# A change to a kernel

A Trainium2 kernel in Tile. Each change is traced through the code before it is run; then its result is given, and at the end why.

## The reference

~~~python
import math
import jax, jax.numpy as jnp
from jax import lax
import numpy as np
D_MODEL = 1024
BATCH = 1
SEQ = 1024
DEPTH = 1
GRID_W = 64
HEAD_DIM = 64
N_Q_HEADS = 8
N_KV_HEADS = 2
GQA_GROUP = N_Q_HEADS // N_KV_HEADS
ATTN_WIDTH = N_Q_HEADS * HEAD_DIM
KV_WIDTH = N_KV_HEADS * HEAD_DIM
Q_BLOCK = 128
AXIAL_DIM = HEAD_DIM // 2
ROPE_THETA = 10000.0
CHUNK = 128
N_GROUPS = 8
GMLP_WIDTH = 512
GROUP_DIM = GMLP_WIDTH // N_GROUPS
N_BRANCHES = 2
EPS = 1e-6
IN_SIZES = (ATTN_WIDTH, KV_WIDTH, KV_WIDTH, ATTN_WIDTH,
            GMLP_WIDTH, GMLP_WIDTH, GMLP_WIDTH, N_BRANCHES * D_MODEL)
IN_WIDTH = sum(IN_SIZES)
IN_SPLITS = tuple(int(s) for s in np.cumsum(IN_SIZES)[:-1])
kernel_name = "hybrid_gqa_axialrope_gmlp_gated_merge"
def rmsnorm(x, gain):
    x32 = x.astype(jnp.float32)
    y = x32 * lax.rsqrt(jnp.mean(x32 * x32, axis=-1, keepdims=True) + EPS)
    return (y * gain.astype(jnp.float32)).astype(x.dtype)
def layernorm(x, gain, bias):
    x32 = x.astype(jnp.float32)
    mu = jnp.mean(x32, axis=-1, keepdims=True)
    var = jnp.mean(jnp.square(x32 - mu), axis=-1, keepdims=True)
    y = (x32 - mu) * lax.rsqrt(var + EPS)
    return (y * gain.astype(jnp.float32) + bias.astype(jnp.float32)).astype(x.dtype)
def rope_half(x, ang):
    n = x.shape[-1] // 2
    x1, x2 = x[..., :n], x[..., n:]
    cos, sin = jnp.cos(ang).astype(x.dtype), jnp.sin(ang).astype(x.dtype)
    return jnp.concatenate([x1 * cos - x2 * sin, x1 * sin + x2 * cos], axis=-1)
def axial_rope(x, row_ang, col_ang):
    return jnp.concatenate([rope_half(x[..., :AXIAL_DIM], row_ang),
                            rope_half(x[..., AXIAL_DIM:], col_ang)], axis=-1)
def block_attention(q, k, v):
    B, S = q.shape[0], q.shape[1]
    n_blk = S // Q_BLOCK
    scale = 1.0 / math.sqrt(HEAD_DIM)
    qb = q.reshape(B, n_blk, Q_BLOCK, N_KV_HEADS, GQA_GROUP, HEAD_DIM).transpose(1, 0, 3, 4, 2, 5)
    kt = k.transpose(0, 2, 1, 3)
    vt = v.transpose(0, 2, 1, 3)
    def one_block(q_blk):
        s = jnp.einsum('bhgqd,bhkd->bhgqk', q_blk, kt).astype(jnp.float32) * scale
        p = jax.nn.softmax(s, axis=-1).astype(vt.dtype)
        return jnp.einsum('bhgqk,bhkd->bhgqd', p, vt)
    o = lax.map(one_block, qb)
    return o.transpose(1, 0, 4, 2, 3, 5).reshape(B, S, ATTN_WIDTH)
def hybrid_layer(x, norm_gain, w_in, q_gain, k_gain, w_proj_attn,
                 ln_v_gain, ln_v_bias, w_spatial, b_spatial, w_proj_gmlp,
                 b_merge, w_out):
    B, S, _ = x.shape
    rows = S // GRID_W
    h = rmsnorm(x, norm_gain)
    z = jnp.einsum('bsd,de->bse', h, w_in)
    q, k, v, gate_a, u_in, v_in, gate_b, g_merge = jnp.split(z, IN_SPLITS, axis=-1)
    row_idx = jnp.repeat(jnp.arange(rows, dtype=jnp.float32), GRID_W)
    col_idx = jnp.tile(jnp.arange(GRID_W, dtype=jnp.float32), rows)
    inv_freq = ROPE_THETA ** (-jnp.arange(0, AXIAL_DIM, 2, dtype=jnp.float32) / AXIAL_DIM)
    row_ang = (row_idx[:, None] * inv_freq)[:, None, :]
    col_ang = (col_idx[:, None] * inv_freq)[:, None, :]
    q = axial_rope(rmsnorm(q.reshape(B, S, N_Q_HEADS, HEAD_DIM), q_gain), row_ang, col_ang)
    k = axial_rope(rmsnorm(k.reshape(B, S, N_KV_HEADS, HEAD_DIM), k_gain), row_ang, col_ang)
    v = v.reshape(B, S, N_KV_HEADS, HEAD_DIM)
    attn = block_attention(q, k, v) * jax.nn.silu(gate_a)
    y_a = jnp.einsum('bse,ed->bsd', attn, w_proj_attn)
    u = jax.nn.gelu(u_in)
    vv = layernorm(jax.nn.gelu(v_in), ln_v_gain, ln_v_bias)
    vv = vv.reshape(B, S // CHUNK, CHUNK, N_GROUPS, GROUP_DIM)
    v_mix = jnp.einsum('gij,bcjgd->bcigd', w_spatial, vv) + b_spatial.T[:, :, None]
    gm = u * v_mix.reshape(B, S, GMLP_WIDTH) * jax.nn.silu(gate_b)
    y_b = jnp.einsum('bse,ed->bsd', gm, w_proj_gmlp)
    g = jax.nn.sigmoid(g_merge.reshape(B, S, N_BRANCHES, D_MODEL) + b_merge)
    y = g[:, :, 0, :] * y_a + g[:, :, 1, :] * y_b
    return x + jnp.einsum('bsd,de->bse', y, w_out)
def setup_inputs(seed: int = 0) -> dict:
    key = jax.random.key(seed)
    ks = jax.random.split(key, 16)
    L = DEPTH
    nrm = lambda k, shape, fan: jax.random.normal(k, shape, jnp.float32) * (fan ** -0.5)
    return {
        "x": jax.random.normal(ks[0], (BATCH, SEQ, D_MODEL), jnp.float32),
        "norm_gain": 1.0 + 0.05 * jax.random.normal(ks[1], (L, D_MODEL), jnp.float32),
        "w_in": nrm(ks[2], (L, D_MODEL, IN_WIDTH), D_MODEL),
        "q_gain": 1.0 + 0.05 * jax.random.normal(ks[3], (L, HEAD_DIM), jnp.float32),
        "k_gain": 1.0 + 0.05 * jax.random.normal(ks[4], (L, HEAD_DIM), jnp.float32),
        "w_proj_attn": nrm(ks[5], (L, ATTN_WIDTH, D_MODEL), ATTN_WIDTH),
        "ln_v_gain": 1.0 + 0.05 * jax.random.normal(ks[6], (L, GMLP_WIDTH), jnp.float32),
        "ln_v_bias": 0.02 * jax.random.normal(ks[7], (L, GMLP_WIDTH), jnp.float32),
        "w_spatial": nrm(ks[8], (L, N_GROUPS, CHUNK, CHUNK), CHUNK),
        "b_spatial": 1.0 + 0.05 * jax.random.normal(ks[9], (L, N_GROUPS, CHUNK), jnp.float32),
        "w_proj_gmlp": nrm(ks[10], (L, GMLP_WIDTH, D_MODEL), GMLP_WIDTH),
        "b_merge": 0.02 * jax.random.normal(ks[11], (L, N_BRANCHES, D_MODEL), jnp.float32),
        "w_out": nrm(ks[12], (L, D_MODEL, D_MODEL), D_MODEL),
        "final_gain": 1.0 + 0.05 * jax.random.normal(ks[13], (D_MODEL,), jnp.float32),
    }
def reference(x, norm_gain, w_in, q_gain, k_gain, w_proj_attn, ln_v_gain, ln_v_bias,
              w_spatial, b_spatial, w_proj_gmlp, b_merge, w_out, final_gain):
    for l in range(DEPTH):
        x = hybrid_layer(x, norm_gain[l], w_in[l], q_gain[l], k_gain[l], w_proj_attn[l],
                         ln_v_gain[l], ln_v_bias[l], w_spatial[l], b_spatial[l],
                         w_proj_gmlp[l], b_merge[l], w_out[l])
    return rmsnorm(x, final_gain)
_drawn_inputs = setup_inputs
def setup_inputs(seed=0):
    import zlib
    import numpy as np
    out = dict(_drawn_inputs(seed))
    spreads = {}
    factors = {'q_gain': 8.0,
     'k_gain': 8.0,
     'w_proj_attn': 3.203,
     'ln_v_gain': 5.473,
     'ln_v_bias': 29.435,
     'b_spatial': 5.721,
     'b_merge': 8.0}
    for name, (base, spread) in spreads.items():
        noise = np.random.default_rng([zlib.crc32(name.encode()), seed]).standard_normal(out[name].shape)
        drawn = base * np.exp(spread * noise) if base else spread * noise
        out[name] = __import__('jax').numpy.asarray(drawn.astype(out[name].dtype))
    for name, factor in factors.items():
        out[name] = (out[name] * factor).astype(out[name].dtype)
    return out
~~~

## The kernel

This version passes the check below.

~~~python
import math
from contextlib import ExitStack
import concourse.bass as bass
import concourse.tile as tile
from concourse import mybir
from concourse.masks import make_identity
from concourse._compat import with_exitstack
F32 = mybir.dt.float32
F32R = mybir.dt.float32r
F16 = mybir.dt.float16
AF = mybir.ActivationFunctionType
ALU = mybir.AluOpType
AX = mybir.AxisListType
P = 128
NT = 8
D = 1024
EPS = 1e-6
PSCALE = 32768.0
VSCALE = 16384.0
QKMAX = 32768.0
GELU_C = math.sqrt(2.0 / math.pi)
W_VIN, W_Q, W_KV, W_TR, W_PROJ, W_OUT = 0, 4, 8, 10, 38, 46
C_GAIN, C_BM, C_LNG, C_LNB, C_BSP, C_QG, C_QGS, C_KG, C_KGS, C_COS, C_SIN, C_END = (
    0, 8, 24, 28, 32, 544, 608, 672, 736, 800, 1312, 1824)
@with_exitstack
def hybrid_block_kernel(
    ctx: ExitStack,
    tc: tile.TileContext,
    x: bass.AP,
    xT: bass.AP,
    wall: bass.AP,
    cst: bass.AP,
    fgr: bass.AP,
    wsp: bass.AP,
    out: bass.AP,
):
    nc = tc.nc
    act, dve, pool, pe = nc.scalar, nc.vector, nc.gpsimd, nc.tensor
    sb = ctx.enter_context(tc.tile_pool(name="sb", bufs=1))
    ps = ctx.enter_context(tc.tile_pool(name="ps", bufs=1, space=bass.MemoryType.PSUM))
    NWARM = 10
    NWE = (act, act)
    NWL = (dve, dve)
    BUFS = {"xh": 8, "xl": 8, "T16": 4, "vS": 1, "P": 2, "p16": 2, "og": 2, "rB": 1, "gg": 6}
    def t4(tag, name, dt=F32, shape=(P, 1024)):
        return sb.tile(list(shape), dt, tag=tag, bufs=BUFS[tag], name=name)
    def t2(name, dt=F32):
        return sb.tile([P, 512], dt, tag="t2", bufs=4, name=name)
    def t8(tag, bufs, name, dt=F32R):
        return sb.tile([P, 2, 1024], dt, tag=tag, bufs=bufs, name=name)
    def junk(name):
        return ps_o(name)
    def small(name, n=1):
        return sb.tile([P, n], F32, tag=f"sm{n}", bufs=8 if n == 1 else 3, name=name)
    def const(shape, name, dt=F32):
        return sb.tile(shape, dt, tag=name, bufs=1, name=name)
    def ps_s(name):
        return ps.tile([P, 1024], F32, tag="S", bufs=3, name=name)
    def ps_o(name):
        return ps.tile([P, 512], F32, tag="o", bufs=1, name=name)
    def ps_z(name):
        return ps.tile([P, 512], F32, tag="z", bufs=1, name=name)
    def ps_oz(i, name):
        return (ps_z if i % 2 else ps_o)(name)
    def H(h):
        return slice(512 * h, 512 * h + 512)
    def C(c):
        return slice(128 * c, 128 * c + 128)
    def heads(ap):
        return ap.rearrange("p (h d) -> p h d", d=64)
    mhalf = const([P, 16], "mhalf")
    dve.memset(mhalf, -0.5)
    mscale = const([P, 1], "mscale")
    dve.memset(mscale, 2.0 ** -28)
    warm = const([P, 1], "warm")
    act.activation(warm, mhalf[:, 0:1], AF.Exp)
    cs = const([P, C_BSP], "cs")
    gain = cs[:, C_GAIN:C_GAIN + 8]
    ident = t2("ident")[:, 0:P]
    make_identity(nc, ident)
    identr = const([P, P], "identr", F32R)
    dve.tensor_copy(identr, ident)
    kT8 = sb.tile([P, 8, 1024], F16, tag="kT", bufs=1, name="kT8")
    kT, identh = kT8[:, 0:4, :], kT8[:, 4, 0:P]
    dve.tensor_copy(identh, ident)
    ones = t2("ones")[:, 0:P]
    dve.memset(ones, 1.0)
    def hi_part(eng, hi, raw):
        if eng is pool:
            pool.tensor_scalar(out=hi, in0=raw, scalar1=1.0, scalar2=1.0, op0=ALU.mult, op1=ALU.mult)
        elif eng is act:
            act.copy(hi, raw)
        else:
            dve.tensor_copy(hi, raw)
    def split(hi, lo, raw, eng, eng_lo=dve):
        hi_part(eng, hi, raw)
        eng_lo.tensor_tensor(out=lo, in0=raw, in1=hi if hi.dtype == F16 else hi.bitcast(F32), op=ALU.subtract)
    def load_w(i, half, tag="wraw", bufs=4):
        raw = sb.tile([P, 512], F32, tag=tag, bufs=bufs, name=f"wraw{i}{half}")
        nc.sync.dma_start(out=raw, in_=wall[i, :, H(half)])
        return raw
    def stream_w(i, half, eng=pool, eng_lo=dve):
        raw = load_w(i, half)
        hi = sb.tile([P, 512], F32R, tag="wh", bufs=3, name=f"wh{i}{half}")
        lo = sb.tile([P, 512], F32R, tag="wl", bufs=3, name=f"wl{i}{half}")
        split(hi, lo, raw, eng, eng_lo)
        return hi, lo
    def power_rstd(dst, ssq, n, inv):
        dve.tensor_scalar(out=dst, in0=ssq, scalar1=inv, scalar2=EPS, op0=ALU.mult, op1=ALU.add)
        pool.tensor_tensor(out=dst, in0=dst, in1=mhalf[:, 0:n], op=ALU.pow)
    warmp = ps_z("warmp")
    for i in range(NWARM):
        pe.matmul(warmp[:, 0:P], ones, ones, start=True, stop=True)
    xh, xl = [], []
    def first_w(j):
        nc.sync.dma_start(out=wr[:, 256 * j:256 * j + 256], in_=wall[W_KV, :, 256 * j:256 * j + 256])
    def load_x(dt):
        raw = t4("T16", f"xraw{dt}")
        hi = t4("xh", f"xh{dt}", F32R)
        lo = t4("xl", f"xl{dt}", F32R)
        cuts = [slice(0, 256), slice(256, 512), H(1)] if dt == 0 else [H(0), H(1)] if dt < 3 else [slice(0, 1024)]
        for i, r in enumerate(cuts):
            nc.sync.dma_start(out=raw[:, r], in_=xT[C(dt), r])
            if dt == 0 and i == 0:
                nc.scalar.dma_start(out=cs, in_=cst[:, 0:C_BSP])
            if dt == 0 and i != 1:
                first_w(i // 2)
        for r in cuts:
            act.activation(hi[:, r], raw[:, r], AF.Copy, scale=gain[:, dt:dt + 1])
            dve.scalar_tensor_tensor(out=lo[:, r], in0=raw[:, r], scalar=gain[:, dt:dt + 1], in1=hi[:, r].bitcast(F32),
                                     op0=ALU.mult, op1=ALU.subtract)
        xh.append(hi)
        xl.append(lo)
        return raw
    ssx = const([P, NT], "ssx")
    def add_square(tt):
        xn = t4("og", f"xn{tt}")
        nc.sync.dma_start(out=xn, in_=x[C(tt), :])
        act.activation(xn, xn, AF.Square, accum_out=ssx[:, tt:tt + 1])
    def mm3(o, ah, al, bh, bl, start, stop):
        pe.matmul(o, ah, bh, start=start, stop=False)
        pe.matmul(o, ah, bl, start=False, stop=False)
        pe.matmul(o, al, bh, start=False, stop=stop)
    kvs = [ps_s(f"kv{b}") for b in range(2)]
    kvb = [s[:, H(h)] for s in kvs for h in range(2)]
    for i in range(4):
        for j in range(2):
            dt = 2 * i + j
            if dt == 0:
                wh = sb.tile([P, 512], F32R, tag="wh", bufs=3, name="whk0")
                wl = sb.tile([P, 512], F32R, tag="wl", bufs=3, name="wlk0")
                wr = sb.tile([P, 512], F32, tag="wraw", bufs=4, name="wrawk0")
            raw = load_x(dt)
            if i == 0:
                r = slice(256 * j, 256 * j + 256)
                split(wh[:, r], wl[:, r], wr[:, r], act)
            elif j == 0:
                wh, wl = stream_w(W_KV + i // 2, i % 2, act)
            r = slice(256 * j, 256 * j + 256)
            for tt in range(NT):
                o = kvb[tt // 2][:, 256 * (tt % 2):256 * (tt % 2) + 256]
                mm3(o, xh[dt][:, C(tt)], xl[dt][:, C(tt)], wh[:, r], wl[:, r],
                    dt == 0 and tt % 2 == 0, dt == 7 and tt % 2 == 1)
    kn = t4("T16", "kn")
    vn = t4("T16", "vn")
    for b in range(4):
        src = kvb[b].rearrange("p (t e) -> p t e", e=256)
        r = slice(256 * b, 256 * b + 256)
        act.copy(kn[:, r].rearrange("p (t e) -> p t e", e=128), src[:, :, 0:128])
        dve.tensor_copy(vn[:, r].rearrange("p (t e) -> p t e", e=128), src[:, :, 128:256])
    def nat_weights(first, dts, between=None):
        ws = []
        for dt in dts:
            raw = load_w(first + dt // 2, dt % 2)
            if dt % 2 == 0:
                hi = t4("P" if dt < 4 else "p16", f"nh{first}{dt}", F32R)
            if dt % 4 == 0:
                lo = t8("ptr", 2, f"nl{first}{dt}")
            l = lo[:, dt % 4 // 2, H(dt % 2)]
            split(hi[:, H(dt % 2)], l, raw, NWE[dt % 2], NWL[dt % 2])
            ws.append((hi[:, H(dt % 2)], l))
            if between is not None:
                between(dt)
        return ws
    def nat_group(name, g, ws):
        sp = ps_s(f"{name}{g}")
        for dt in range(8):
            for k in range(2):
                c = C(2 * g + k)
                mm3(sp[:, H(k)], xh[dt][:, c], xl[dt][:, c], ws[dt][0], ws[dt][1], dt == 0, dt == 7)
        return sp
    wv = nat_weights(W_VIN, range(8), add_square)
    ssp = ps_z("ssx")
    gsq = small("gsq")
    gs = const([P, NT], "gs")
    act.activation(gs, gain, AF.Square, accum_out=gsq)
    pe.matmul(ssp[:, 16:17], ones, gsq, start=True, stop=True)
    gsc = const([P, 6], "gsc")
    dve.tensor_scalar(out=gsc[:, 0:1], in0=ssp[:, 16:17], scalar1=2.0 ** -16, scalar2=1e-30, op0=ALU.mult, op1=ALU.add)
    pool.tensor_tensor(out=gsc[:, 0:1], in0=gsc[:, 0:1], in1=mhalf[:, 0:1], op=ALU.pow)
    dve.reciprocal(gsc[:, 1:2], gsc[:, 0:1])
    dve.tensor_scalar(out=gs, in0=gain, scalar1=gsc[:, 0:1], scalar2=None, op0=ALU.mult)
    rstd = const([P, NT], "rstd")
    power_rstd(rstd, ssx, NT, 1.0 / D)
    bmh = const([P, 16], "bmh")
    dve.tensor_scalar(out=bmh, in0=cs[:, C_BM:C_BM + 16], scalar1=0.5, scalar2=None, op0=ALU.mult)
    rstdh = const([P, NT], "rstdh")
    dve.tensor_scalar(out=rstdh, in0=rstd, scalar1=0.5, scalar2=None, op0=ALU.mult)
    rsq = const([P, NT], "rsq")
    dve.tensor_tensor(out=rsq, in0=rstd, in1=rstd, op=ALU.mult)
    wsh = t4("og", "wsh", F32R)
    wsl = t4("og", "wsl", F32R)
    wsr = []
    for h in range(2):
        raw = sb.tile([P, 512], F32, tag="wraw", bufs=4, name=f"wspr{h}")
        wsr.append(raw)
        nc.sync.dma_start(out=raw, in_=wsp[:, H(h)])
        split(wsh[:, H(h)], wsl[:, H(h)], raw, act)
    bsp = t2("bsp")
    nc.sync.dma_start(out=bsp, in_=cst[:, C_BSP:C_BSP + 512])
    bterm = sb.tile([P, 4, 128], F32, tag="wraw", bufs=4, name="bterm")
    for h in range(2):
        pt = ps_o(f"wsum{h}")
        pe.matmul(pt, ones, wsr[h], start=True, stop=True)
        for t in (2 * h, 2 * h + 1):
            for g2 in range(2):
                rows = slice(64 * g2, 64 * g2 + 64)
                dve.scalar_tensor_tensor(
                    out=bterm[rows, t, :], in0=pt[rows, C(2 * (t % 2) + g2)], scalar=cs[rows, C_LNB + t:C_LNB + t + 1],
                    in1=bsp[rows, C(t)], op0=ALU.mult, op1=ALU.add)
    def gelu_of_half(w, t):
        act.activation(t, w, AF.Square, scale=2.0)
        dve.scalar_tensor_tensor(out=t, in0=t, scalar=1.0 / 0.044715, in1=w, op0=ALU.add, op1=ALU.mult)
        act.activation(t, t, AF.Tanh, scale=2.0 * GELU_C * 0.044715)
        dve.scalar_tensor_tensor(out=t, in0=t, scalar=1.0, in1=w, op0=ALU.add, op1=ALU.mult)
    def v_post(c, w):
        g = t2(f"vg{c}")
        gelu_of_half(w, g)
        st = small(f"st{c}", 6)
        dve.bn_stats(st, g)
        mv = small(f"mv{c}", 2)
        dve.bn_aggr(mv, st)
        rs = small(f"rs{c}")
        power_rstd(rs, mv[:, 1:2], 1, 1.0)
        dve.tensor_scalar(out=g, in0=g, scalar1=mv[:, 0:1], scalar2=rs, op0=ALU.subtract, op1=ALU.mult)
        vh = sb.tile([P, 512], F32R, tag="wh", bufs=3, name=f"vh{c}")
        vl = sb.tile([P, 512], F32R, tag="wl", bufs=3, name=f"vl{c}")
        split(vh, vl, g, act)
        return vh, vl
    def spatial(c, vhl):
        vh, vl = vhl
        pt = ps_s(f"sp{c}")
        for t in range(4):
            r = slice(256 * t, 256 * t + 256)
            mm3(pt[:, r], vh[:, C(t)], vl[:, C(t)], wsh[:, r], wsl[:, r], True, True)
        p3 = pt.rearrange("p (k i) -> p k i", k=4)
        for g2 in range(2):
            rows = slice(64 * g2, 64 * g2 + 64)
            act.copy(vm[rows, :, C(c)], p3[rows, :, C(g2)])
    def head_norm(src, tmp, t0, n, name):
        act.activation(tmp, src, AF.Square)
        f = small(name, 16)
        f3 = f.rearrange("p (t h) -> p t h", t=n)
        bc = [P, n, 16 // n]
        dve.tensor_reduce(out=f, in_=heads(tmp), axis=AX.X, op=ALU.add)
        dve.tensor_tensor(out=f3, in0=f3, in1=rsq[:, t0:t0 + n, None].broadcast_to(bc), op=ALU.mult)
        power_rstd(f, f, 16, 1.0 / 64)
        dve.tensor_tensor(out=f3, in0=f3, in1=rstd[:, t0:t0 + n, None].broadcast_to(bc), op=ALU.mult)
        dve.tensor_tensor(out=heads(src), in0=heads(src), in1=f[:, :, None].broadcast_to([P, 16, 64]), op=ALU.mult)
    def rope(src, tmp, A, B, n, nh):
        for k in range(n if nh > 2 else nh):
            def pick(ap, shared):
                v = ap.rearrange("p (t h a b c) -> p t h a b c", t=n, h=nh, a=2, b=2)
                return v[:, k] if nh > 2 else v[:, :, k]
            s5, t5 = pick(src, False), pick(tmp, False)
            b5 = B.rearrange("p t (a b c) -> p t a b c", a=2, b=2)
            b5 = b5[:, k:k + 1] if nh > 2 else b5
            for b in range(2):
                dve.tensor_tensor(out=t5[:, :, :, b, :], in0=s5[:, :, :, 1 - b, :],
                                   in1=b5[:, :, :, b, :].broadcast_to([P, 8, 2, 16]), op=ALU.mult)
        s4 = src.rearrange("p (t h d) -> p t h d", t=n, h=nh)
        dve.tensor_tensor(out=s4, in0=s4, in1=A[:, :, None, :].broadcast_to([P, n, nh, 64]), op=ALU.mult)
        dve.tensor_tensor(out=src, in0=src, in1=tmp, op=ALU.add)
    def q_post(g, qst):
        tmp = t4(("rB", "rB", "T16", "T16")[g], f"qtmp{g}")
        head_norm(qst, tmp, 2 * g, 2, f"qf{g}")
        rope(qst, tmp, Aq[:, 2 * g:2 * g + 2], Bq[:, 2 * g:2 * g + 2], 2, 8)
        q4 = qst.rearrange("p (t h d) -> p t h d", h=8, d=64)
        for k in range(2):
            tt = 2 * g + k
            qs = t4("og", f"qs{tt}", F16).rearrange("p (h d) -> p h d", d=128)
            act.copy(qs[:, :, 0:64], q4[:, k])
            dve.tensor_tensor(out=qs[:, :, 64:128], in0=q4[:, k], in1=qs[:, :, 0:64], op=ALU.subtract)
            full = ps.tile([P, 2, 1024], F16, tag="S", bufs=3, name=f"qtp{tt}") if QTP[g] == "s" else None
            for hh in range(2):
                if full is not None:
                    pt = full[:, hh, 0:512]
                else:
                    pt = ps.tile([P, 512], F16, tag=QTP[g][hh], bufs=1, name=f"qtp{tt}{hh}")
                for h in range(4):
                    pe.transpose(pt[:, C(h)], qs[:, 4 * hh + h, :], identh)
                for i in range(2):
                    act.copy(qT[2 * hh + i][:, :, C(tt)],
                             pt[:, 256 * i:256 * i + 256].rearrange("p (h t) -> p h t", t=128))
    QTP = ("oz", "oo", "s", "s")
    vm = sb.tile([P, 4, 1024], F32, tag="vm", bufs=1, name="vm")
    vst = {}
    def v_group(g):
        sp = nat_group("v", g, wv)
        for k in range(2):
            c = 2 * g + k
            if c % 4 == 0:
                vst["t"] = t8("qT", 4, f"vst{c}", F32)
            vst[c] = vst["t"][:, c % 4 // 2, H(c % 2)]
            act.activation(vst[c], sp[:, H(k)], AF.Copy, scale=rstdh[:, c:c + 1])
    def v_finish(g):
        for c in (2 * g, 2 * g + 1):
            spatial(c, v_post(c, vst[c]))
    v_group(0)
    v_group(1)
    v_group(2)
    v_finish(0)
    v_group(3)
    v_finish(1)
    ktmp = t4("T16", "ktmp")
    rtk = t8("qT", 4, "rtk", F32)
    tq = t4("T16", "tabq")
    tabq = [tq[:, H(i)] for i in range(2)]
    nc.sync.dma_start(out=rtk[:, 0, :], in_=cst[:, C_COS:C_END])
    gq = t2("gq")
    nc.sync.dma_start(out=gq[:, 0:256], in_=cst[:, C_QG:C_QG + 256])
    gsz = gsc[:, 2:6]
    for i in range(2):
        dve.tensor_reduce(out=gsz[:, i:i + 1], in_=gq[:, 128 * i:128 * i + 64], axis=AX.X, op=ALU.max,
                          apply_absolute_value=True)
    dve.tensor_scalar(out=gsz[:, 2:3], in0=gsz[:, 0:1], scalar1=gsz[:, 1:2], scalar2=1e-30, op0=ALU.mult, op1=ALU.max)
    pool.tensor_tensor(out=gsz[:, 2:3], in0=gsz[:, 2:3], in1=mhalf[:, 0:1], op=ALU.pow)
    dve.tensor_scalar(out=gsz[:, 3:4], in0=gsz[:, 2:3], scalar1=QKMAX / math.sqrt(32.0), scalar2=1.0,
                      op0=ALU.mult, op1=ALU.min)
    dve.tensor_scalar(out=gsz[:, 2:3], in0=gsz[:, 2:3], scalar1=gsz[:, 3:4], scalar2=1.0 / math.sqrt(8.0),
                      op0=ALU.mult, op1=ALU.mult)
    for i in range(2):
        dve.tensor_scalar(out=gq[:, C(i)], in0=gq[:, C(i)], scalar1=gsz[:, 2:3], scalar2=gsz[:, 1 - i:2 - i],
                          op0=ALU.mult, op1=ALU.mult)
    for tab, o in (((rtk[:, 1, H(0)], rtk[:, 1, H(1)]), 128), (tabq, 0)):
        for half in range(2):
            dve.tensor_tensor(
                out=heads(tab[half]), in0=heads(rtk[:, 0, H(half)]),
                in1=gq[:, None, o + 64 * half:o + 64 * half + 64].broadcast_to([P, 8, 64]),
                op=ALU.mult)
    Aq, Bq = (heads(t) for t in tabq)
    Ak, Bk = (heads(rtk[:, 1, H(i)]) for i in range(2))
    vS = sb.tile([P, 8, 2, 128], F16, tag="vS", bufs=1, name="vS")
    v3 = vn.rearrange("p (t e) -> p t e", e=128)
    dve.tensor_tensor(out=v3, in0=v3, in1=rstd[:, :, None].broadcast_to([P, 8, 128]), op=ALU.mult)
    vscr = t2("vscr")
    vab, dgv, vinv = (vscr[:, C(i)] for i in range(3))
    e2 = vscr[:, 384:448]
    dve.tensor_reduce(out=vab, in_=vn.rearrange("p (t e) -> p e t", e=128), axis=AX.X, op=ALU.max,
                      apply_absolute_value=True)
    vmx = small("vmx")
    pt = ps_o("vabT")
    pe.transpose(pt[:, 0:P], vab, identr.bitcast(F32))
    dve.tensor_reduce(out=vmx, in_=pt[:, 0:P], axis=AX.X, op=ALU.max)
    dve.tensor_scalar(out=vmx, in0=vmx, scalar1=1e-30, scalar2=None, op0=ALU.max)
    dve.tensor_scalar(out=dgv, in0=identr.bitcast(F32), scalar1=vmx, scalar2=None, op0=ALU.mult)
    pt = ps_z("vmxB")
    pe.matmul(pt[:, 0:P], ones, dgv, start=True, stop=True)
    dve.reciprocal(vinv, pt[:, 0:P])
    dve.tensor_tensor(out=e2, in0=identr[:, 0:64].bitcast(F32), in1=identr[:, 64:128].bitcast(F32), op=ALU.add)
    dve.tensor_tensor(out=vab.rearrange("p (v d) -> p v d", v=2), in0=pt[:, 0:P].rearrange("p (v d) -> p v d", v=2),
                      in1=e2[:, None, :].broadcast_to([P, 2, 64]), op=ALU.mult)
    vsc = const([P, 2], "vsc")
    dve.tensor_reduce(out=vsc, in_=vab.rearrange("p (v d) -> p v d", v=2), axis=AX.X, op=ALU.add)
    dve.tensor_scalar(out=vsc, in0=vsc, scalar1=1.0 / (PSCALE * VSCALE), scalar2=None, op0=ALU.mult)
    dve.tensor_tensor(out=v3, in0=v3, in1=vinv[:, None, :].broadcast_to([P, 8, 128]), op=ALU.mult)
    v4 = vn.rearrange("p (t h d) -> p t h d", h=2, d=64)
    act.activation(vS[:, :, :, 0:64], v4, AF.Copy, scale=VSCALE)
    dve.scalar_tensor_tensor(out=vS[:, :, :, 64:128], in0=v4, scalar=VSCALE, in1=vS[:, :, :, 0:64],
                             op0=ALU.mult, op1=ALU.subtract)
    head_norm(kn, ktmp, 0, 8, "kf")
    rope(kn, ktmp, Ak, Bk, 8, 2)
    k16 = t4("T16", "k16", F16, (P, 2048))
    khl = [k16[:, 0:1024], k16[:, 1024:2048]]
    split(khl[0], khl[1], kn, act)
    for t2k in range(4):
        pt = ps.tile([P, 512], F16, tag="oz"[t2k % 2], bufs=1, name=f"ktp{t2k}")
        for s in range(2):
            for k in range(2):
                pe.transpose(pt[:, C(2 * s + k)], khl[s][:, C(2 * t2k + k)], identh)
        p3 = pt.rearrange("p (s k) -> p s k", s=2)
        for v in range(2):
            for half in range(2):
                dst = kT[64 * half:64 * half + 64, 2 * v:2 * v + 2, 256 * t2k:256 * t2k + 256]
                src = p3[64 * v:64 * v + 64]
                if half == v:
                    dve.tensor_copy(dst, src)
                else:
                    act.copy(dst, src)
    wq = nat_weights(W_Q, range(8))
    qsts = {}
    def q_group(g):
        sp = nat_group("q", g, wq)
        qsts[g] = t4("T16", f"qst{g}")
        act.copy(qsts[g], sp)
    q_group(0)
    v_finish(2)
    q_group(1)
    v_finish(3)
    qT2 = [sb.tile([P, 2, 2, 1024], F16, tag="qT", bufs=4, name=f"qT{i}") for i in range(2)]
    qT = [qT2[j // 2][:, j % 2] for j in range(4)]
    q_post(0, qsts[0])
    q_group(2)
    q_post(1, qsts[1])
    q_group(3)
    rB = t4("rB", "rB")
    for hh in range(2):
        dg = t2(f"dg{hh}")
        for k in range(4):
            tt = 4 * hh + k
            dve.tensor_scalar(out=dg[:, C(k)], in0=identr.bitcast(F32), scalar1=rstdh[:, tt:tt + 1], scalar2=None, op0=ALU.mult)
        if hh == 0:
            rp = ps_s("rb")
        pe.matmul(rp[:, H(hh)], ones, dg, start=True, stop=True)
    act.copy(rB, rp)
    for t in range(4):
        m3 = vm[:, t, :].rearrange("p (c i) -> p c i", i=128)
        dve.scalar_tensor_tensor(out=m3, in0=m3, scalar=cs[:, C_LNG + t:C_LNG + t + 1],
                                 in1=bterm[:, t:t + 1, :].broadcast_to([P, 8, 128]),
                                 op0=ALU.mult, op1=ALU.add)
    def z_mm(o, ws, h, dts=range(8)):
        for dt in dts:
            wh, wl = ws[dt // 4]
            pe.matmul(o, wh[:, C(dt % 4)], xh[dt][:, H(h)], start=(dt == 0), stop=False)
            pe.matmul(o, wh[:, C(dt % 4)], xl[dt][:, H(h)], start=False, stop=False)
            pe.matmul(o, wl[:, C(dt % 4)], xh[dt][:, H(h)], start=False, stop=(dt == 7))
    def silu2(zp, h, name):
        w = t2(f"{name}w")
        dve.tensor_tensor(out=w, in0=zp, in1=rB[:, H(h)], op=ALU.mult)
        t = t2(f"{name}t")
        act.activation(t, w, AF.Tanh)
        dve.scalar_tensor_tensor(out=t, in0=t, scalar=1.0, in1=w, op0=ALU.add, op1=ALU.mult)
        return t
    FB = (ps_z,)
    nfill = []
    def fill_bank(name):
        nfill.append(name)
        return FB[len(nfill) - 1](name) if len(nfill) <= len(FB) else ps_z(name)
    def fill_u(et, h, ws):
        zp = fill_bank(f"u{et}{h}")
        z_mm(zp, ws, h)
        w = t2(f"uw{et}{h}")
        dve.tensor_tensor(out=w, in0=zp, in1=rB[:, H(h)], op=ALU.mult)
        t = t2(f"ut{et}{h}")
        gelu_of_half(w, t)
        pool.tensor_tensor(out=vm[:, et, H(h)], in0=vm[:, et, H(h)], in1=t, op=ALU.mult)
    def fill_b(et, h, ws):
        zp = fill_bank(f"gb{et}{h}")
        z_mm(zp, ws, h)
        t = silu2(zp, h, f"gb{et}{h}")
        pool.tensor_tensor(out=vm[:, et, H(h)], in0=vm[:, et, H(h)], in1=t, op=ALU.mult)
    og, gat = {}, {}
    def fill_a(et, h, ws):
        zp = fill_bank(f"ga{et}{h}")
        z_mm(zp, ws, h)
        t = silu2(zp, h, f"ga{et}{h}")
        if et % 2 == 0 and h == 0:
            w = t8("qT", 4, f"gat{et}", F32)
            for i in range(2):
                gat[et // 2, i] = w[:, :, H(i)]
        dve.scalar_tensor_tensor(out=gat[et // 2, h][:, et % 2, :], in0=t, scalar=vsc[:, et // 2:et // 2 + 1],
                                 in1=og[et][:, H(h)], op0=ALU.mult, op1=ALU.mult)
    T16 = {}
    WENG = (act, pool)
    GSP = (act, act)
    GLO = (dve, dve, dve, dve)
    PTAG = ("T16", "P", "P")
    QTAG = ("T16", "p16", "p16")
    LATE = (1, 5)
    PMIN, QMIN = 12, 12
    def scores(j, qt, h):
        sp = ps_s(f"s{j}{qt}{h}")
        v = j // 2
        qs = qT[j][:, h, C(qt)]
        for hf in range(2):
            pe.matmul(sp[:, H(hf)], qs, kT[:, 2 * v, H(hf)], start=True, stop=False)
            pe.matmul(sp[:, H(hf)], qs, kT[:, 2 * v + 1, H(hf)], start=False, stop=True)
        nm = small(f"nm{j}{qt}{h}")
        dve.tensor_reduce(out=nm, in_=sp, axis=AX.X, op=ALU.max, negate=True)
        n = 16 * j + 2 * qt + h
        Pt = t4(PTAG[n % len(PTAG)] if n >= PMIN else "P", f"P{j}{qt}{h}")
        rsum = small(f"rsum{j}{qt}{h}")
        act.activation(Pt, sp, AF.Exp, bias=nm, accum_out=rsum)
        ri = small(f"ri{j}{qt}{h}")
        act.mul(ri, rsum, 1.0 / PSCALE)
        dve.reciprocal(ri, ri)
        p16 = t4(QTAG[n % len(QTAG)] if n >= QMIN else "p16", f"p16{j}{qt}{h}", F16, (P, 2048))
        hi, lo = p16[:, 0:1024], p16[:, 1024:2048]
        act.activation(hi, Pt, AF.Copy, scale=ri)
        dve.scalar_tensor_tensor(out=lo, in0=Pt, scalar=ri, in1=hi, op0=ALU.mult, op1=ALU.subtract)
        if h == 0:
            T16[j, qt] = sb.tile([P, 2, 16, 128], F16, tag="ptr", bufs=2, name=f"T{j}{qt}")
        nc.sync.dma_start_transpose(T16[j, qt][:, h], p16)
    def mix(j, qt):
        v = j // 2
        ot = ps_o(f"o{j}{qt}")
        T = T16[j, qt]
        for kt in range(8):
            for p in range(2):
                pe.matmul(ot[:, 0:256], vS[:, kt, v, :], T[:, :, 8 * p + kt, :],
                          start=(kt == 0 and p == 0), stop=(kt == 7 and p == 1))
        o2 = sb.tile([64, 256], F32, tag="o2", bufs=1, name=f"o2{j}{qt}")
        act.copy(o2, ot[64:128, 0:256])
        if qt == 0:
            og[j] = t4("og", f"og{j}")
        for h in range(2):
            dve.tensor_tensor(out=og[j][64 * h:64 * h + 64, C(qt)], in0=ot[0:64, C(h)], in1=o2[:, C(h)], op=ALU.add)
    order = ["u2", "a0", "u0", "b1", "u1", "u3", "a1", "b0", "b2", "b3", "a2", "a3"]
    halves = [(o[0], int(o[1]), h) for o in order for h in range(2)]
    ramp = 2
    steps = len(halves) - ramp
    plan = {}
    last = 0
    for i, (k, et, h) in enumerate(halves[ramp:]):
        last = max(last, i * 32 // steps, 8 * et + 4 * h + 3 if k == "a" else 0)
        plan.setdefault(31 if i == steps - 1 else last, []).append((k, et, h))
    hs = [(j, qt, h) for j in range(4) for qt in range(NT) for h in range(2)]
    ws = {}
    base = {"a": 0, "u": 4, "b": 8}
    fill = {"a": fill_a, "u": fill_u, "b": fill_b}
    def run_fill(k, et, h):
        if h == 0:
            ws[k, et] = [stream_w(W_TR + base[k] + et, i, *WENG) for i in range(2)]
        fill[k](et, h, ws[k, et])
    ahead = 5
    for n in range(ahead):
        scores(*hs[n])
    late = {LATE[0]: 2, LATE[1]: 3}
    for i, f in enumerate(halves[:ramp]):
        run_fill(*f)
        if i in late:
            q_post(late[i], qsts[late[i]])
    for n in range(32):
        if ramp + n in late:
            q_post(late[ramp + n], qsts[late[ramp + n]])
        for m in (2 * n + ahead, 2 * n + ahead + 1):
            if m < 64:
                scores(*hs[m])
        mix(*hs[2 * n][:2])
        for f in plan.get(n, []):
            run_fill(*f)
    gmh = sb.tile([P, 4, 1024], F32R, tag="kT", bufs=1, name="gmh")
    gml = []
    for et in range(4):
        gml.append(t4("xl", f"gml{et}", F32R))
        split(gmh[:, et, :], gml[et], vm[:, et, :], GSP[et % 2], GLO[et])
    y_hi = sb.tile([P, 4, 1024], F32, tag="vm", bufs=1, name="y47")
    ys = [t4(("P", "p16")[dt // 2], f"y{dt}") if dt < 4 else y_hi[:, dt - 4, :] for dt in range(8)]
    def proj_b(dt):
        yp = ps_s(f"yb{dt}")
        hi, lo = stream_w(W_PROJ + dt, 1, act, dve)
        for h in range(2):
            for et in range(4):
                mm3(yp[:, H(h)], hi[:, C(et)], lo[:, C(et)], gmh[:, et, H(h)], gml[et][:, H(h)], et == 0, et == 3)
        act.copy(ys[dt], yp)
    def make_forms(q, n, alloc, B, e_sub, e_hi, e_lo):
        count = [0]
        def put(key, raw):
            i = count[0]
            count[0] += 1
            hi, lo = alloc(key, i)
            split(hi, lo, raw, e_hi[i % len(e_hi)], e_lo[i % len(e_lo)])
            for j in range(n):
                B.setdefault(key, []).append((hi[:, j, :], lo[:, j, :]))
        def sub(i, dst, u, v):
            e_sub[i].tensor_tensor(out=dst, in0=u, in1=v, op=ALU.subtract)
        put("11", q[0, 0])
        sub(0, q[0, 0], q[0, 1], q[0, 0])
        put("T1", q[0, 0])
        put("22", q[1, 1])
        sub(1, q[0, 1], q[1, 1], q[0, 1])
        sub(2, q[1, 1], q[1, 1], q[0, 0])
        put("T3", q[0, 1])
        put("T2", q[1, 1])
        put("21", q[1, 0])
        sub(3, q[1, 0], q[1, 0], q[1, 1])
        put("T4", q[1, 0])
    nscale = []
    def unit_scale(ss, n, name):
        nscale.append(name)
        pt = ps_oz(len(nscale), f"us{name}")
        for i in range(n):
            pe.matmul(pt[:, 0:1], mscale.broadcast_to([P, P]), ss[:, i:i + 1], start=(i == 0), stop=(i == n - 1))
        sc = sb.tile([P, 2], F32, tag="sc", bufs=3, name=f"sc{name}")
        act.copy(sc[:, 1:2], pt[:, 0:1])
        pool.tensor_scalar(out=sc[:, 1:2], in0=sc[:, 1:2], scalar1=1.0, scalar2=1e-30, op0=ALU.mult, op1=ALU.add)
        pool.tensor_tensor(out=sc[:, 0:1], in0=sc[:, 1:2], in1=mhalf[:, 0:1], op=ALU.pow)
        pool.tensor_tensor(out=sc[:, 1:2], in0=sc[:, 1:2], in1=sc[:, 0:1], op=ALU.mult)
        pool.tensor_scalar(out=sc[:, 1:2], in0=sc[:, 1:2], scalar1=gsc[:, 1:2], scalar2=1.0, op0=ALU.mult, op1=ALU.mult)
        return sc
    def split16(hi, lo, raw, sc, how):
        if how == "dve":
            act.activation(hi, raw, AF.Copy, scale=sc[:, 0:1])
            dve.scalar_tensor_tensor(out=lo, in0=raw, scalar=sc[:, 0:1], in1=hi, op0=ALU.mult, op1=ALU.subtract)
        else:
            act.activation(raw, raw, AF.Copy, scale=sc[:, 0:1])
            split(hi, lo, raw, pool if how == "pool" else act, pool)
    def seven(name, n, w, B, c, weights):
        def product(key, raw):
            hi, lo = weights(key, raw)
            bank = ps_s(f"{name}{key}")[:, H(0)]
            for j in range(n):
                mm3(bank, hi[:, C(j)], lo[:, C(j)], *B[key][j], j == 0, j == n - 1)
            return bank
        def add(dst, bank, other):
            dve.tensor_tensor(out=dst, in0=bank, in1=other, op=ALU.add)
        a11, a12, a21, a22, s1, s2 = w
        p1 = t2(f"p1{name}")
        act.copy(p1, product("11", a11))
        add(c[0][0], product("21", a12), p1)
        add(c[0][1], product("T2", s2), p1)
        dve.tensor_tensor(out=s2, in0=a12, in1=s2, op=ALU.subtract)
        add(c[1][0], product("T3", a21), c[0][1])
        o = product("T1", s1)
        add(c[1][1], o, c[1][0])
        add(c[0][1], o, c[0][1])
        add(c[0][1], product("22", s2), c[0][1])
        yield
        add(c[1][0], product("T4", a22), c[1][0])
        yield
    def sums(a11, a12, a21, a22, s1, s2):
        dve.tensor_tensor(out=s1, in0=a21, in1=a22, op=ALU.add)
        dve.tensor_tensor(out=s2, in0=s1, in1=a11, op=ALU.subtract)
        dve.tensor_tensor(out=a21, in0=a11, in1=a21, op=ALU.subtract)
        return a11, a12, a21, a22, s1, s2
    GPW = "dve"
    GGTAGS = "xl xl xl rB"
    GAT = ("xh", "xh", "xh", "xh", "kT", "kT", "xl")
    W16B = 4
    WHB = 3
    YB = 2
    XT = ("xh", "xh", "xh", "xh")
    XFTAGS = "ptr og og vS ptr T16 T16 T16 T16 xl xl xl"
    WPL = (dve, dve)
    ASUB = (dve, dve, dve, dve)
    AHI = (act, act)
    ALO = (dve, dve)
    XSUB = (dve, dve, dve, dve)
    XHI = (act, act)
    XLO = (dve, dve)
    XCS = (0, 1, 3, 5)
    EARLY = 2
    MORDER = "w0 g0 w1 g1 w2 A a0 g2 w3 g3 w4 a1 g4 w5 g5 w6 a2 g6 w7 a3 o g7"
    gk = []
    def g_tile(key, i):
        if GAT[i] == "kT":
            if not gk:
                t = sb.tile([P, 4, 2, 512], F32R, tag="kT", bufs=1, name="gk")
                gk.extend(t[:, k] for k in range(4))
            return gk.pop(0), gk.pop(0)
        return [t4(GAT[i], f"gf{key}{p}", F32R).rearrange("p (j t) -> p j t", j=2) for p in range(2)]
    XB, xraw, xfn = {}, {}, []
    XFT = XFTAGS.split()
    def load_chunk(j):
        for dt in (j, j + 4):
            xraw[dt] = t4(XT[j], f"xraw{dt}")
            nc.sync.dma_start(out=xraw[dt], in_=xT[C(dt), :])
    def x_chunk(j):
        q = {}
        for r in range(2):
            dt = j + 4 * r
            for h in range(2):
                t = q[r, h] = xraw[dt][:, None, H(h)]
                dve.scalar_tensor_tensor(out=xraw[dt][:, H(h)], in0=xraw[dt][:, H(h)], scalar=gs[:, dt:dt + 1],
                                         in1=rB[:, H(h)], op0=ALU.mult, op1=ALU.mult)
        def xf_tile(key, i):
            if not xfn:
                tag = XFT.pop(0)
                if tag == "ptr":
                    t = sb.tile([P, 4, 2, 1, 512], F16, tag="ptr", bufs=2, name=f"xf{key}{j}")
                else:
                    t = t4(tag, f"xf{key}{j}", F16, (P, 2048)).rearrange("p (n f k t) -> p n f k t", n=2, f=2, k=1)
                xfn.extend(t[:, n] for n in range(t.shape[1]))
            t = xfn.pop(0)
            return t[:, 0], t[:, 1]
        make_forms(q, 1, xf_tile, XB, XSUB, XHI, XLO)
    for j in range(2):
        load_chunk(j)
    for dt in range(8):
        proj_b(dt)
        if dt in XCS:
            j = XCS.index(dt)
            x_chunk(j)
            if j + 2 < 4:
                load_chunk(j + 2)
    def halves_of(t):
        return [t[:, H(0)], t[:, H(1)]]
    def proj_pair(i, b, G, dst):
        r0, r1 = load_w(W_PROJ + 2 * i, b), load_w(W_PROJ + 2 * i + 1, b)
        s12 = t2(f"ps{b}{i}")
        w = sums(r0[:, 0:256], r0[:, 256:512], r1[:, 0:256], r1[:, 256:512], s12[:, 0:256], s12[:, 256:512])
        count = [0]
        def weights(key, raw):
            t = sb.tile([P, 2, 256], F32R, tag="wh", bufs=WHB, name=f"wp{b}{i}{key}")
            split(t[:, 0], t[:, 1], raw, act, WPL[count[0] % len(WPL)])
            count[0] += 1
            return t[:, 0], t[:, 1]
        for _ in seven(f"y{b}{i}", 2, w, G, [halves_of(d) for d in dst], weights):
            pass
    def pair_weights(dt):
        t = t8("qT", 4, f"graw{dt}", F32)
        nc.sync.dma_start(out=t[:, 0, :], in_=wall[W_TR + 20 + dt])
        nc.sync.dma_start(out=t[:, 1, :], in_=wall[W_TR + 12 + dt])
        a21, a22, a11, a12 = (t[:, k, H(h)] for k in range(2) for h in range(2))
        ss = small(f"gss{dt}", 4)
        for i, t in enumerate((a21, a22, a11, a12)):
            act.activation(junk(f"gsq{dt}{i}"), t, AF.Square, accum_out=ss[:, i:i + 1])
        sc = unit_scale(ss, 4, f"g{dt}")
        return sums(a11, a12, a21, a22, t2(f"s1{dt}"), t2(f"s2{dt}")), sc
    def pair(dt, w, sc):
        def weights(key, raw):
            t = sb.tile([P, 2, 512], F16, tag="wl", bufs=3, name=f"wg{dt}{key}")
            split16(t[:, 0], t[:, 1], raw, sc, GPW)
            return t[:, 0], t[:, 1]
        ga, gb = (t4(GGT.pop(0), f"g{k}{dt}") for k in "ab")
        it = seven(f"g{dt}", 4, w, XB, [halves_of(ga), halves_of(gb)], weights)
        next(it)
        act.activation(ga, ga, AF.Tanh, bias=bmh[:, dt:dt + 1], scale=sc[:, 1:2])
        next(it)
        act.activation(gb, gb, AF.Tanh, bias=bmh[:, 8 + dt:9 + dt], scale=sc[:, 1:2])
        return ga, gb
    GGT = GGTAGS.split() * 16
    def merge(dt, ga, gb, ya):
        dve.scalar_tensor_tensor(out=ga, in0=ga, scalar=1.0, in1=ya, op0=ALU.add, op1=ALU.mult)
        dve.scalar_tensor_tensor(out=ys[dt], in0=gb, scalar=1.0, in1=ys[dt], op0=ALU.add, op1=ALU.mult)
        dve.tensor_tensor(out=ys[dt], in0=ys[dt], in1=ga, op=ALU.add)
    gates, GA, pws, yas = {}, {}, {}, {}
    yhl, who = {}, []
    wor, who4 = [], []
    def load_out():
        for dt in range(8):
            raw = t4("xh", f"wor{dt}")
            nc.sync.dma_start(out=raw, in_=wall[W_OUT + dt])
            wor.append(raw)
    def out_weight(dt):
        if dt == 0:
            who4.append(sb.tile([P, 4, 1024], F32R, tag="kT", bufs=1, name="who"))
        if dt < 2:
            hi, lo = who4[0][:, 2 * dt, :], who4[0][:, 2 * dt + 1, :]
        else:
            hi, lo = (t4(t, f"wo{dt}{k}", F32R) for k, t in enumerate(WOT[dt - 2].split()))
        act.copy(hi, wor[dt])
        dve.tensor_tensor(out=lo, in0=wor[dt], in1=hi.bitcast(F32), op=ALU.subtract)
        who.append((hi, lo))
    WOT = ("xl xl", "xh xh", "xh xh", "og og", "xh xh", "xh vS")
    def split_y(dt):
        if dt < 4:
            t = t8("qT", 4, f"yhl{dt}")
            hi, lo = t[:, 0, :], t[:, 1, :]
        elif dt < 6:
            t = t8("ptr", 2, f"yhl{dt}")
            hi, lo = t[:, 0, :], t[:, 1, :]
        else:
            hi, lo = (t4("T16", f"y{k}{dt}", F32R) for k in "hl")
        act.activation(hi, ys[dt], AF.Copy, scale=0.5)
        dve.scalar_tensor_tensor(out=lo, in0=ys[dt], scalar=0.5, in1=hi.bitcast(F32), op0=ALU.mult, op1=ALU.subtract)
        yhl[dt] = hi, lo
    def try_merge(dt):
        if dt in gates and dt in yas:
            merge(dt, *gates.pop(dt), yas.pop(dt))
    for step in MORDER.split():
        i = int(step[1:] or 0)
        if step[0] == "w":
            pws[i] = pair_weights(i)
        elif step == "A":
            make_forms(gat, 2, g_tile, GA, ASUB, AHI, ALO)
        elif step == "o":
            load_out()
            for dt in range(EARLY):
                out_weight(dt)
                split_y(dt)
        elif step[0] == "g":
            gates[i] = pair(i, *pws.pop(i))
            try_merge(i)
        elif step[0] == "a":
            t = t8("qT", 4, f"ya{i}", F32)
            for k in range(2):
                yas[2 * i + k] = t[:, k, :]
            proj_pair(i, 0, GA, [yas[2 * i], yas[2 * i + 1]])
            for k in range(2):
                try_merge(2 * i + k)
    def finish(tt):
        xn = xr[tt]
        rs = small(f"rs{tt}")
        sq = t4("xl", f"sq{tt}")
        act.activation(sq, xn, AF.Square, accum_out=rs)
        dve.tensor_scalar(out=rs, in0=rs, scalar1=1.0 / D, scalar2=EPS, op0=ALU.mult, op1=ALU.add)
        pool.tensor_tensor(out=rs, in0=rs, in1=mhalf[:, 0:1], op=ALU.pow)
        dve.scalar_tensor_tensor(out=xn, in0=xn, scalar=rs, in1=fg, op0=ALU.mult, op1=ALU.mult)
        nc.sync.dma_start(out=out[C(tt), :], in_=xn)
    def finish_last(tt, h, o, ss):
        xn, y = xr[tt], sqy[:, 1, :]
        dve.tensor_tensor(out=xn[:, H(h)], in0=o, in1=xn[:, H(h)], op=ALU.add)
        act.activation(sqy[:, 0, H(h)], xn[:, H(h)], AF.Square, accum_out=ss[:, h:h + 1])
        if h == 0:
            dve.tensor_scalar(out=ss[:, 2:3], in0=ss[:, 0:1], scalar1=1.0 / D, scalar2=EPS, op0=ALU.mult, op1=ALU.add)
        else:
            dve.scalar_tensor_tensor(out=ss[:, 2:3], in0=ss[:, 1:2], scalar=1.0 / D, in1=ss[:, 2:3],
                                     op0=ALU.mult, op1=ALU.add)
        dve.tensor_tensor(out=y[:, H(h)], in0=xn[:, H(h)], in1=fg[:, H(h)], op=ALU.mult)
        if h == 0:
            return
        pool.tensor_tensor(out=ss[:, 3:4], in0=ss[:, 2:3], in1=mhalf[:, 0:1], op=ALU.pow)
        act.activation(y[:, H(0)], y[:, H(0)], AF.Copy, scale=ss[:, 3:4])
        nc.scalar.dma_start(out=out[C(tt), H(0)], in_=y[:, H(0)])
        dve.tensor_scalar(out=y[:, H(1)], in0=y[:, H(1)], scalar1=ss[:, 3:4], scalar2=None, op0=ALU.mult)
        nc.sync.dma_start(out=out[C(tt), H(1)], in_=y[:, H(1)])
    for dt in range(EARLY, 8):
        out_weight(dt)
        split_y(dt)
    xr = [t4(tag, f"xr{i}") for i, tag in enumerate("P P p16 p16 rB".split())]
    xr4 = sb.tile([P, 4, 1024], F32, tag="vm", bufs=1, name="xr4")
    xr += [xr4[:, i, :] for i in range(3)]
    for i in range(8):
        nc.sync.dma_start(out=xr[i], in_=x[C(i), :])
    fg = t4("xl", "fg")
    nc.sync.dma_start(out=fg, in_=fgr)
    sqy = t8("qT", 4, "sqy", F32)
    sums = small("sums", 4)
    def out_mm(sp, tt, dt, h):
        (yh, yl), (ph, pl) = yhl[dt], who[dt]
        mm3(sp, yh[:, C(tt)], yl[:, C(tt)], ph[:, H(h)], pl[:, H(h)], dt == 0, dt == 7)
    FIRST = 3
    sps = [ps_s(f"out{tt}") for tt in range(FIRST)]
    for dt in range(8):
        for tt in range(FIRST):
            for h in range(2):
                out_mm(sps[tt][:, H(h)], tt, dt, h)
    for tt in range(FIRST, 7):
        sps.append(ps_s(f"out{tt}"))
        for h in range(2):
            for dt in range(8):
                out_mm(sps[tt][:, H(h)], tt, dt, h)
    last = [ps_oz(h, f"out7{h}") for h in range(2)]
    for h in range(2):
        for dt in range(8):
            out_mm(last[h], 7, dt, h)
    for tt in range(7):
        dve.tensor_tensor(out=xr[tt], in0=sps[tt], in1=xr[tt], op=ALU.add)
        finish(tt)
    for h in range(2):
        finish_last(7, h, last[h], sums)
def _layout(a):
    import numpy as np
    f = np.float32
    x = a["x"][0]
    w = a["w_in"][0]
    def nat(cols, per):
        m = w[:, cols].reshape(8 // per, per, 128, -1).transpose(0, 2, 1, 3)
        return m.reshape(8 // per, 128, 1024)
    tr = np.concatenate([w[:, 768:1792], w[:, 2304:4864]], axis=1)
    tr = tr.reshape(8, 128, 28, 128).transpose(2, 1, 0, 3).reshape(28, 128, 1024)
    pj = np.stack([a["w_proj_attn"][0], a["w_proj_gmlp"][0]])
    pj = pj.reshape(2, 4, 128, 8, 128).transpose(3, 2, 0, 1, 4).reshape(8, 128, 1024)
    wall = np.concatenate([nat(slice(1792, 2304), 2), nat(slice(0, 512), 2), nat(slice(512, 768), 4),
                           tr, pj, a["w_out"][0].reshape(8, 128, 1024)])
    t = np.arange(1024)
    inv = f(10000.0) ** (-np.arange(0, 32, 2, dtype=f) / f(32))
    ra = (t // 64).astype(f)[:, None] * inv
    ca = (t % 64).astype(f)[:, None] * inv
    cos = np.concatenate([np.cos(ra), np.cos(ra), np.cos(ca), np.cos(ca)], axis=1)
    sin = np.concatenate([-np.sin(ra), np.sin(ra), -np.sin(ca), np.sin(ca)], axis=1)
    cos, sin = (m.astype(f).reshape(8, 128, 64).transpose(1, 0, 2).reshape(128, 512) for m in (cos, sin))
    def swap(g):
        return g.reshape(2, 2, 16)[:, ::-1].reshape(64)
    def rep(v):
        return np.broadcast_to(v, (128,) + v.shape).reshape(128, -1)
    qg, kg = a["q_gain"][0], a["k_gain"][0]
    bs = np.repeat(a["b_spatial"][0].reshape(4, 2, 128), 64, axis=1).transpose(1, 0, 2).reshape(128, 512)
    cst = np.concatenate([
        a["norm_gain"][0].reshape(8, 128).T, a["b_merge"][0].reshape(16, 128).T,
        a["ln_v_gain"][0].reshape(4, 128).T, a["ln_v_bias"][0].reshape(4, 128).T, bs,
        rep(qg), rep(swap(qg)), rep(kg), rep(swap(kg)), cos, sin], axis=1)
    wsp = a["w_spatial"][0].transpose(2, 0, 1).reshape(128, 1024)
    arrays = [x, x.T, wall, cst, rep(a["final_gain"]), wsp]
    return [np.ascontiguousarray(v) for v in arrays]
_NAMES = ["x", "xT", "wall", "cst", "fgr", "wsp"]
def kernel(**inputs):
    import numpy as _np
    import concourse.bacc as _bacc
    import concourse.tile as _tile
    from concourse import mybir as _mybir
    from concourse.bass_utils import run_bass_kernel_spmd as _run
    ins = {k: _np.asarray(v) for k, v in inputs.items()}
    nc = _bacc.Bacc("TRN2", target_bir_lowering=False, num_devices=1, dynamic_dma_scratch_size=1024)
    arrays, args = {}, []
    for name, a in zip(_NAMES, _layout(ins)):
        arrays[f"in_{name}_dram"] = a
        args.append(nc.dram_tensor(f"in_{name}_dram", a.shape, _mybir.dt.from_np(a.dtype), kind="ExternalInput").ap())
    args.append(nc.dram_tensor("out_0_dram", (1024, 1024), _mybir.dt.float32, kind="ExternalOutput").ap())
    with _tile.TileContext(nc, schedule_with_timeline_sim=True) as tc:
        hybrid_block_kernel(tc, *args)
    r = _run(nc, [arrays], core_ids=[0])
    return r.results[0]["out_0_dram"].reshape(1, 1024, 1024)
~~~

## The check

Each version is built for the chip and then run in the instruction-level simulator with its race detector on. The run must end, and the outputs must be finite and agree with the reference within bounds. A version can fail by a data race, a semaphore race, a deadlock, NaN or inf, wrong values, a read of memory that it has not written, or a refusal by the build. The simulator fills memory that was never written with NaN and refuses most reads of bytes that still belong to an earlier tile. Tile gives a tile its slot at its first write; tiles of one tag take their slots in the order in which the code first writes them, while other ready work may be reordered; a deadlock over slots is found when the kernel is built. The race detector takes semaphore waits and drains, with what follows from them, as order. Queue order serves between TensorE's matmuls and transposes, except in the row-tile case below; on another engine it does not order a compute instruction's write after an earlier compute instruction's read, whatever the distance. It also counts as data races, when nothing orders them, two engines on one PSUM bank and 32-partition quadrant, reads included; two matmuls from different row tiles of one tiling mode into one bank and quadrant; and two Pool instructions in which different Q7 cores both read or both write the same 16 partitions, the cores being counted from each operand's start partition. A wait on an engine's compute instruction covers its earlier compute instructions. Most reads of SBUF or PSUM bytes last written under another tensor's name are refused, padding included.

## Change 1, to the kernel above

~~~diff
--- before.py
+++ after.py
@@ -81,7 +81,8 @@
     identr = const([P, P], "identr", F32R)
     dve.tensor_copy(identr, ident)
     kT8 = sb.tile([P, 8, 1024], F16, tag="kT", bufs=1, name="kT8")
-    kT, identh = kT8[:, 0:4, :], kT8[:, 4, 0:P]
+    kT = kT8[:, 0:4, :]
+    identh = const([P, P], "identh", F16)
     dve.tensor_copy(identh, ident)
     ones = t2("ones")[:, 0:P]
     dve.memset(ones, 1.0)
@@ -499,22 +500,27 @@
         act.activation(hi, Pt, AF.Copy, scale=ri)
         dve.scalar_tensor_tensor(out=lo, in0=Pt, scalar=ri, in1=hi, op0=ALU.mult, op1=ALU.subtract)
         if h == 0:
-            T16[j, qt] = sb.tile([P, 2, 16, 128], F16, tag="ptr", bufs=2, name=f"T{j}{qt}")
+            t = qt % 4
+            if t < 2:
+                T16[j, qt] = sb.tile([P, 2, 16, 128], F16, tag="ptr", bufs=2, name=f"T{j}{qt}")
+            else:
+                T16[j, qt] = tst[t - 2]
         nc.sync.dma_start_transpose(T16[j, qt][:, h], p16)
+    tst = [kT8[:, 4:8, :].rearrange("p (h a) (k q) -> p h (a k) q", h=2, q=128),
+           sb.tile([P, 2, 16, 128], F16, tag="qT", bufs=4, name="Tst")]
     def mix(j, qt):
         v = j // 2
         ot = ps_o(f"o{j}{qt}")
-        T = T16[j, qt]
-        for kt in range(8):
-            for p in range(2):
-                pe.matmul(ot[:, 0:256], vS[:, kt, v, :], T[:, :, 8 * p + kt, :],
-                          start=(kt == 0 and p == 0), stop=(kt == 7 and p == 1))
-        o2 = sb.tile([64, 256], F32, tag="o2", bufs=1, name=f"o2{j}{qt}")
-        act.copy(o2, ot[64:128, 0:256])
         if qt == 0:
             og[j] = t4("og", f"og{j}")
-        for h in range(2):
-            dve.tensor_tensor(out=og[j][64 * h:64 * h + 64, C(qt)], in0=ot[0:64, C(h)], in1=o2[:, C(h)], op=ALU.add)
+        parts = [(kt, vl, p) for kt in range(8) for vl, p in ((0, 0), (1, 0), (0, 1))]
+        for k in range(2):
+            T = T16[j, qt + k]
+            for n, (kt, vl, p) in enumerate(parts):
+                for h in range(2):
+                    pe.matmul(ot[64 * h:64 * h + 64, C(k)], vS[:, kt, v, 64 * vl:64 * vl + 64], T[:, h, 8 * p + kt, :],
+                              start=(n == 0), stop=(n == len(parts) - 1))
+        act.copy(og[j][:, 128 * qt:128 * qt + 256], ot[:, 0:256])
     order = ["u2", "a0", "u0", "b1", "u1", "u3", "a1", "b0", "b2", "b3", "a2", "a3"]
     halves = [(o[0], int(o[1]), h) for o in order for h in range(2)]
     ramp = 2
@@ -546,7 +552,8 @@
         for m in (2 * n + ahead, 2 * n + ahead + 1):
             if m < 64:
                 scores(*hs[m])
-        mix(*hs[2 * n][:2])
+            if n % 2 and m % 2:
+                mix(*hs[2 * n - 2][:2])
         for f in plan.get(n, []):
             run_fill(*f)
     gmh = sb.tile([P, 4, 1024], F32R, tag="kT", bufs=1, name="gmh")
~~~

### Trace

1. The hunks in order.
 - Hunk 1: `identh` leaves `kT8[:, 4, 0:P]` for its own [128,128] F16 tile. `kT` stays `kT8[:, 0:4, :]`.
 - Hunk 2, `scores`: `T16[j, qt]` takes a `ptr` tile for `qt % 4` in 0, 1, and `tst[0]` (a view of `kT8[:, 4:8, :]`) or `tst[1]` (`Tst`, tag `qT`) for 2, 3.
 - Hunk 2, `mix`: it handles two query tiles, with 64-column matmuls into `ot[64h:64h+64, C(k)]` and one `act.copy` to `og`. `o2` goes.
 - Hunk 3: `mix` runs only for odd `n`, after score `m = 2n+5`.

2. `identh`: `const([P, P], "identh", F16)` is written at once by `dve.tensor_copy(identh, ident)`, before any transpose. Its readers are the `ktp` and `qtp` transposes, all later. Space: 256 bytes per partition are added, and `o2`, [64,256] F32, returned 1024. The total shrinks. `kT8` now gets its first write from the `ktp` copies; the next tile of that tag, `gmh`, still comes after all its users.

3. Is `tst` bound when `scores` runs? The list is built in the enclosing function after the `def` and before `for n in range(ahead)`. It is bound.

4. Shape of `tst[0]`: `kT8[:, 4:8, :]` is [128,4,1024]. With h=2, a=2; with q=128, k=8. The strides are h 2048, a 1024, k 128, q 1. Since 8·128 = 1024, `(a k)` merges into 16 steps of 128. The shape is [128,2,16,128], as the `ptr` tile has. Its byte offset in the tile is 4·1024·2 = 8192, a multiple of 32, and the dtype is two bytes, which the Trainium skill's DMA page asks of a transpose. Planes 0 to 3 of `kT` end where plane 4 begins, so nothing overlaps.

5. Buffer rotation by hand. Before the loop, m = 0..4. At n=0: m=5, 6, so pairs 0, 1 (`ptr`), 2 (`tst[0]`), and the first half of 3 (`tst[1]`). At n=1: m=7 finishes pair 3, then `mix(*hs[0][:2])` reads pairs 0 and 1, then m=8 opens pair 4 in a new `ptr` tile. At n=2: m=9, 10, pair 4 and half of 5. At n=3: m=11, then `hs[4]`, pairs 2 and 3, then m=12 writes pair 6 into `tst[0]`.

6. The same for any odd n: the mix reads pairs n-1 and n; scores have reached pair n+2. The next, m = 2n+6, is pair n+3, whose buffer is that of pair n-1, just read in program order. Pair n+4 takes pair n's. So each rewrite follows its read in the code, and Tile turns this into a wait; the reused `tst` views are still tracked as accesses of `kT8` and `Tst`. Last trip, n=31: m=67 is no score, but the mix test stands outside `if m < 64`, so `hs[60]` = (3, 6) runs with pairs 30 and 31.

7. Could a slot wait form a cycle? Pair 4's transpose waits for the mix of pairs 0 and 1, which needs m=0..3 only. Later Sync DMAs may sit behind it, but that mix needs none of them. The waits all point back in program order.

8. Tag `qT`, four slots of 8 KiB. In order of first write: `vst0`, `vst4`, `rtk`, `qT0`, `qT1`, `Tst` (m=6, n=0), `gat0`, `gat2`. `Tst` is [2,16,128] F16, 8192 bytes, so it fits. `a0` h=0 falls at n=3, after m=6, with `vst0`, `vst4` and `rtk` already read out. The live set is then `qT0`, `qT1`, `Tst`, `gat0`: full. Where does `gat2` go? `a2` is i=18, giving max(last, 576//22 = 26, 19) = 26. `qT0` holds j=0 and 1, last read by m=31, issued at n=13. Its slot is free long before. Later `graw0` and `graw1` take those of `qT1` and `Tst`, after the last scores and mix, beside the two `gat` tiles.

9. Tag `og`, two slots. `og[0]` is first written at n=1, still before `q_post(3)` at n=3 (index `ramp + n` = 5), so the tag order is the old one. `og[1]` comes at n=9, after `a0` h=1 at n=7; `og[2]` at n=17, after `a1` h=1 at n=16; `og[3]` at n=25.

10. Does a fill read `og` columns not yet written? `fill_a(et, h)` is planned no earlier than n = 8et+4h+3. That n is odd, and its mix covers qt 4h+2 and 4h+3 in the score loop, ahead of the fills. For et=0, h=0 this is n=3, pairs 2 and 3: exactly in time. For et=3, h=1, n=31 likewise.

11. PSUM groups. `ot` is one bank, single-buffered. For k=0, h=0 starts in quadrants 0 and 1, h=1 in quadrants 2 and 3. The Trainium skill's PSUM page makes the zero region the bank by the quadrants written, so interleaved groups do not clear each other. For k=1, the start clears bits over columns C(0) too, but k=0 is finished and data stay. `spatial` does this already with two 256-column groups per bank.

12. Row tiles: the contraction is 128 rows for every matmul, so there is one row tile and two column tiles (64 wide, at 0 and 64). The Trainium skill's tensor page takes the column tile from the output's start partition and allows 64; column tiles may share a bank on disjoint partitions. Each operand has legal shape: lhsT [128,64] F16, rhs [128,128] F16, output [64,128]. `act.copy` waits on the tile's matmuls before reading the bank.

13. Values. The old form summed (vhi + vlo)(Phi + Plo). `parts` keeps hi·hi, lo·hi and hi·lo; the lost lo·lo term is near 2^-22 relative. The layout: head h at partitions 64h, tile qt+k at `C(k)`, copied to columns 128·qt to +256. This equals the old `og[j][64h.., C(qt)]`. The index `8*p + kt` matches `p16` hi in 0:1024 and lo in 1024:2048. `vsc` scaling is unchanged.

14. Among the removed waits are those around `o2` and the two DVE adds, whose work is gone. Transposes stay on the one Sync queue, so there is one transposing stream.

15. No fault was found. The riskiest new access is the rewrite of `tst[0]` at m=12; `mix(*hs[2 * n - 2][:2])` placed after the odd m closes it. What remains is the acceptance of the `(a k)` merge and the derived column tile. A pass is forecast.

Verdict before the run: it passes the check (chance of passing: 84 in 100).

### Result

The version passed the check. It also gave the right result on a Trainium2 chip.

## Why change 1 passed

A near version gave wrong values:

~~~text
output 0 (1, 1024, 1024): relative error 2.202e-01 (under 2e-2 is asked for); farthest at (0, 307, 203): -2.040091037750244 for 1.1097997426986694
~~~

From that version to this one:

~~~diff
--- before.py
+++ after.py
@@ -553,6 +553,6 @@
             if m < 64:
                 scores(*hs[m])
-        if n % 2:
-            mix(*hs[2 * n - 2][:2])
+            if n % 2 and m % 2:
+                mix(*hs[2 * n - 2][:2])
         for f in plan.get(n, []):
             run_fill(*f)
~~~

`tst[0]` and `tst[1]` are fixed views, not fresh tiles, so nothing but program order decides which contents `mix` reads. The weakest place is pair 6, the first reuse of `tst[0]`. Score m = 12 at n = 3 starts it, and the same trip mixes pairs 2 and 3.

`if n % 2 and m % 2:` inside the `m` loop puts `mix(*hs[4][:2])` after m = 11, which completes pair 5, and before m = 12. The write then follows the read, and Tile makes it wait.

The near version mixed after both scores. There m = 12 transposed into `T16[0, 6][:, 0]`, which is the h = 0 half of `tst[0]`, before the mix read `T16[0, 2]`. The order was kept faithfully, so there was no race, only the wrong probabilities. The same happens at n = 7, 11, 15, 19, 23 and 27; at n = 31 no score is left.

The `ptr` pairs are spared, because a new `sb.tile` waits for the old tile's release. The message fits: the farthest element is at row 307, in query tile 2 (rows 256 to 383), one of those held in `tst[0]`. That it stems from this overwrite follows from the code; the message names no pair. The rule comes from the code and from Tile's tracking of accesses in program order.

The trace in hindsight. The forecast was right. Steps 5 and 6 decided it: pair n+3 reuses the buffer of pair n-1 and is opened at m = 2n+6, one score after the mix. Recounted: n = 3 gives m = 11, `hs[4]`, then m = 12; n = 31 gives m = 67 and `hs[60]`, pairs 30 and 31. A `fill_a` planned at its earliest trip, n = 8et+4h+3, meets its mix exactly, and `a2` falls at 576//22 = 26.

The pass settles the doubts left in step 15: the `(a k)` merge was accepted, and so were the 64-column outputs at partition 64; the chip run also gave the right result.

To carry over. When a kernel reuses a fixed view as a buffer in place of a freshly allocated tile, check in program order that every read of the old contents comes before the first write of the new; Tile orders the accesses as written and will keep a wrong order without complaint.
